# A change to a kernel

A Trainium2 kernel in raw Bass. Each change is traced through the code before it is run; then its result is given, and at the end why.

## The inputs

From the reference program:

~~~python
D_MODEL = 1024
BATCH = 1
SEQ = 512
DEPTH = 2
DEC_BATCH = 1
DEC_SEQ = 64
PAST_LEN = 512
CHUNK = 64
Q_BLOCK = 128
EPS = 1e-6
D_RNN = D_MODEL
LRU_BLOCKS = 16
LRU_BLOCK_W = D_RNN // LRU_BLOCKS
CONV_W = 4
LRU_C = 8.0
N_HEADS = 16
NOPE_DIM = 64
ROPE_DIM = 32
QK_DIM = NOPE_DIM + ROPE_DIM
V_DIM = D_MODEL // N_HEADS
Q_LORA = 384
KV_LORA = 256
ROPE_BASE = 10000.0
N_MEM = 256
MEM_HEADS = 4
MEM_HEAD_DIM = D_MODEL // MEM_HEADS
D_FF = 2816
N_EXPERTS = 8
TOP_K = 2
EXPERT_FF = 1024
N_DENSE = (DEPTH + 1) // 2
N_MOE = DEPTH // 2
SPLIT_POINTS = (D_RNN, 2 * D_RNN, 2 * D_RNN + Q_LORA, 2 * D_RNN + Q_LORA + KV_LORA,
                2 * D_RNN + Q_LORA + KV_LORA + ROPE_DIM, 2 * D_RNN + Q_LORA + KV_LORA + ROPE_DIM + D_MODEL)
IN_COLS = 2 * D_RNN + Q_LORA + KV_LORA + ROPE_DIM + 2 * D_MODEL
kernel_name = 'hybrid_rglru_mla_stream_step'
~~~

The reference program's inputs, by name, type and shape:

~~~text
x_prompt: float32 [1, 512, 1024]
x_sample: float32 [1, 64, 1024]
cache_ckv: float32 [2, 1, 512, 256]
cache_krope: float32 [2, 1, 512, 32]
cache_mem_k: float32 [2, 1, 256, 4, 256]
cache_mem_v: float32 [2, 1, 256, 4, 256]
state_lru: float32 [2, 1, 1024]
state_conv: float32 [2, 1, 3, 1024]
mem_prompt: float32 [1, 256, 1024]
norm_mix: float32 [2, 1024]
w_in: float32 [2, 1024, 4768]
conv_w: float32 [2, 4, 1024]
conv_b: float32 [2, 1024]
lru_wa: float32 [2, 16, 64, 64]
lru_ba: float32 [2, 1024]
lru_wi: float32 [2, 16, 64, 64]
lru_bi: float32 [2, 1024]
lru_lambda: float32 [2, 1024]
q_lat_norm: float32 [2, 384]
w_uq: float32 [2, 384, 1536]
kv_lat_norm: float32 [2, 256]
w_uk: float32 [2, 256, 1024]
w_uv: float32 [2, 256, 1024]
q_head_norm: float32 [2, 96]
k_head_norm: float32 [2, 96]
w_out: float32 [2, 1024, 1024]
norm_mem: float32 [2, 1024]
mem_in_norm: float32 [2, 1024]
w_mq: float32 [2, 1024, 1024]
w_mk: float32 [2, 1024, 1024]
w_mv: float32 [2, 1024, 1024]
w_mo: float32 [2, 1024, 1024]
mq_head_norm: float32 [2, 256]
mk_head_norm: float32 [2, 256]
norm_ffn: float32 [2, 1024]
ffn_w1: float32 [1, 1024, 2816]
ffn_w3: float32 [1, 1024, 2816]
ffn_w2: float32 [1, 2816, 1024]
moe_router: float32 [1, 1024, 8]
moe_router_b: float32 [1, 8]
moe_w1: float32 [1, 8, 1024, 1024]
moe_w3: float32 [1, 8, 1024, 1024]
moe_w2: float32 [1, 8, 1024, 1024]
~~~

## The kernel

This version passes the check below. Parts that the changes do not touch are left out, as marked.

~~~python
from contextlib import ExitStack
import concourse.bass as bass
from concourse import mybir
F32 = mybir.dt.float32
F32R = mybir.dt.float32r
I32 = mybir.dt.int32
U32 = mybir.dt.uint32
ALU = mybir.AluOpType
ACT = mybir.ActivationFunctionType
AX_X = mybir.AxisListType.X
P = 128
D = 1024
C = D // P
SEQ, NEW, PAST = 512, 64, 512
T = SEQ + NEW
HALF = T // 2
TT = 5
KT = 9
KEYS = SEQ + NEW + PAST
DEPTH = 2
N_HEADS, NOPE, ROPE, QK = 16, 64, 32, 96
Q_LORA, KV_LORA = 384, 256
# ... lines 23 to 28 left out
SPLITS = 3
LATE = BLOCKS - 2
EPS = 1e-6
UW = 256
UNIT = C * UW
UA = (3 + 2) * UW
CONV = 580
# ... lines 36 to 42 left out
class Tally:
    def __init__(self, engine):
        self.engine, self.base, self.cur, self.per, self.i = engine, {}, {}, {}, None
    def loop(self, turns, **per):
        yield from range(turns)
    def next(self, name):
        if self.i is None:
            self.base[name] = self.base.get(name, 0) + 1
            return Mark(self.base[name], self.base[name], None, 0)
        self.cur[name] = self.cur.get(name, 0) + 1
        k = self.base.get(name, 0) + self.cur[name]
        return Mark(k, k, self.i, self.per.get(name, 0))
# ... lines 55 to 58 left out
        for _ in range(n):
# ... lines 60 to 63 left out
    def at(self, plus=0, each=1):
        v = (self.k + plus) * each
        return v if self.i is None else self.i * (self.per * each) + v
# ... lines 67 to 109 left out
def following(b):
    return ups(b + 1)[0:3] if b + 1 < BLOCKS else downs(b)
# ... lines 112 to 129 stand in the diff
    return ap.rearrange("p (c n) -> p c n", n=UW)
def stream_step_kernel(nc, ins, outs):
    ctx = ExitStack()
    with ctx:
        top = [(nc.sbuf_base + 31) // 32 * 32]
        def at(name, shape, dt, offset):
            return nc.alloc_sbuf_tensor_at(name, shape, dt, offset=offset)
# ... lines 137 to 141 left out
        def fixed(name, shape, dt=F32):
# ... lines 143 to 145 left out
        X = fixed("X", [P, C, T])
# ... lines 147 to 149 left out
        WL0 = top[0]
# ... lines 151 to 154 left out
        ones = fixed("ones", [P, P])
# ... lines 156 to 160 left out
        nwt = fixed("nwt", [P, 6, 24])
        RK = fixed("RK", [P, 3, 24])
# ... lines 163 to 168 left out
        krs = fixed("krs", [P, KT])
# ... lines 170 to 177 left out
            def put(name, shape, dt=F32):
                t = at(name, shape, dt, o[0])
                o[0] += nbytes(shape)
                assert o[0] <= end, (name, o[0], end)
                ends[name] = o[0]
                return t
            return put
        put = region(A0, B0)
        XH, XL = put("XH", [P, C, T], F32R), put("XL", [P, C, T], F32R)
        put = region(B0, W0)
        YH, YL = put("YH", [P, C, T], F32R), put("YL", [P, C, T], F32R)
        put = region(B0, W0)
        REC, TGA = put("REC", [P, C, T]), put("TGA", [P, C, T])
        put = region(B0, W0)
        TOK = put("TOK", [P, TT, D])
        put = region(W0)
        PST = put("PST", [DEPTH * ROWS, D])
        put = region(W0)
# ... lines 196 to 206 left out
        put = region(W0)
        CQH, CQL = put("CQH", [P, 3, T], F32R), put("CQL", [P, 3, T], F32R)
# ... lines 209 to 214 left out
        put = region(A0, B0)
        ZQ = put("ZQ", [P, TT, Q_LORA])
        KR1, KR2 = put("KR1", [P, TT, ROPE]), put("KR2", [P, TT, ROPE])
        KRS = put("KRS", [P, KT, ROPE])
        put = region(rest)
# ... lines 220 to 226 stand in the diff
        put = region(A0, B0)
        KF = put("KF", [P, KT, 2, 64])
        VH, VL = put("VH", [P, KT, 2, 64], F32R), put("VL", [P, KT, 2, 64], F32R)
        KA = put("KA", [P, KT, 2, P])
        KTH, KTL = put("KTH", [P, KEYS], F32R), put("KTL", [P, KEYS], F32R)
        QSQ = [put("QSQ0", [P, T]), at("QSQ1", [P, T], F32, WL0 - 4 * (UNIT - UA))]
        AO = put("AO", [P, T])
        put = region(W0)
        MTH, MTL = put("MTH", [P, C, N_MEM], F32R), put("MTL", [P, C, N_MEM], F32R)
        GMK = put("GMK", [P, MEM_D])
        QF = put("QF", [P, 2, T])
# ... lines 238 to 246 left out
        put = region(W0)
# ... lines 248 to 251 left out
        put = region(A0, B0)
        XG = put("XG", [P, C, T])
        put = region(A0, B0)
        WH3, WL3 = put("WH3", [P, UNIT], F32R), put("WL3", [P, UNIT], F32R)
        SELT = [put("SELT0", [P, T], F32R)]
        put = region(W0)
# ... lines 258 to 286 left out
        put = region(B0 + nbytes([P, TT, D]), W0)
# ... lines 288 to 290 left out
        FINAL = [(at("YH0", [P, D], F32R, XB_AT), at("YL0", [P, D], F32R, XB_AT + 4 * D)),
                 (at("YH1", [P, D], F32R, XT_AT), at("YL1", [P, D], F32R, XT_AT + 4 * D))]
        SPLIT = [(WH[:, 0], WL[:, 0]), (WH[:, 1], WL[:, 1]), (WH3[:], WL3[:])]
# ... lines 294 to 298 left out
        ACC = ctx.enter_context(nc.psum_tensor("ACC", [P, 2, 2, 512], F32))
        TP = ctx.enter_context(nc.psum_tensor("TP", [P, 4, 512], F32))
# ... lines 301 to 305 left out
        def halves(bank_pair):
            return bank_pair[:, :, 0:HALF]
        def rows(tt):
            return NEW if tt == 4 else P
# ... lines 310 to 313 left out
        def key_tiles(tensor, kt, n=4, r=P):
# ... lines 315 to 317 left out
        def free_b(n):
            return s["b_free%d" % (n % 4)]
# ... lines 320 to 323 left out
        def _(pe):
            t = Tally(pe)
            def product(out, a, b, first=True, last=True):
                nc.tensor.matmul(out, a[0], b[0], start=first, stop=False)
                nc.tensor.matmul(out, a[0], b[1], start=False, stop=False)
                return nc.tensor.matmul(out, a[1], b[0], start=False, stop=last)
# ... lines 330 to 342 left out
            def features(source, chunks=C):
                wh, wl = (unit3(w) for w in weights())
                for m in range(2):
                    bank = open_acc()
                    for c in range(chunks):
                        for h in range(2):
                            cols = slice(h * HALF, (h + 1) * HALF)
# ... lines 350 to 384 left out
            for layer in range(DEPTH):
                norm_statistics()
                for i in t.loop(C // 2, **PER["mix", "pe"]):
# ... lines 388 to 391 left out
                    for f in range(2):
                        for gate in range(2):
                            for h in range(2):
                                bank = open_tp()
                                cols = slice(h * (CONV // 2), (h + 1) * (CONV // 2))
# ... lines 397 to 399 left out
                for n in (UW, UW, LAT - 2 * UW):
                    wh, wl = (unit3(w) for w in weights())
                    for pair in ((0, 1), (2, 3), (4,)):
                        bank = open_acc()
                        for h, tt in enumerate(pair):
                            cols = slice(tt * P, tt * P + rows(tt))
# ... lines 406 to 436 left out
                def bank_a(name):
                    n = layer * len(A_AT) + A_AT[name]
                    if n >= 2:
                        pe.wait_ge(free_a(n), n // 2)
                    return ACC[:, n % 2]
                def bank_b(name):
                    n = layer * len(B_AT) + B_AT[name]
                    if n >= 4:
                        pe.wait_ge(free_b(n), n // 4)
                    return TP[:, n % 4]
                def emptied_b(*names):
                    for name in names:
                        n = layer * len(B_AT) + B_AT[name]
                        pe.wait_ge(free_b(n), n // 4 + 1)
                def keys_and_values(wkv, pair, groups):
                    for g in groups:
                        bank = bank_a(("kv", pair, g))
                        for k, kt in enumerate(((0, 1, 2, 3), (5, 6, 7, 8), (4,))[g]):
                            cols, r = slice(key_col(kt), key_col(kt) + rows(kt)), rows(kt)
                            for c in range(2):
# ... lines 457 to 470 stand in the diff
                    for n, tiles in enumerate(((0, 1, 2, 3), (5, 6, 7, 4), (8,))):
                        bank = bank_b(("kt", head, n))
                        for kt in tiles:
                            at0 = key_col(kt) - key_col(min(tiles))
# ... lines 475 to 487 stand in the diff
                    def prompt(bank, h, tt):
                        cols, n = slice(tt * P, (tt + 1) * P), (tt + 1) * P
                        product(bank[:, h, 0:n], (qh[:, cols], ql[:, cols]), (KTH[:, 0:n], KTL[:, 0:n]), True, False)
                        return nc.tensor.matmul(bank[:, h, n - P:n], MK[0:1, 0:P], MK[0:1, P:2 * P], start=False, stop=True)
                    pe.wait_ge(s["q_lo"], layer * N_HEADS + head + 1)
                    emptied_b(*(("kt", head, n) for n in range(3)))
# ... lines 494 to 498 left out
                    mm.then_inc(s["a_ready"], 1)
                    bank = bank_a(("s23", head))
                    prompt(bank, 0, 2)
                    prompt(bank, 1, 3).then_inc(s["a_ready"], 1)
                def turn_probabilities(head, n, blocks):
# ... lines 504 to 506 left out
                    mm.then_inc(s["b_ready"], 1)
                def turn_first(head):
                    pe.wait_ge(s["p01"], layer * N_HEADS + head + 1)
                    turn_probabilities(head, 0, [P01[0], P01[1][:, 0:P], P01[1][:, P:2 * P]])
                    bank = bank_b(("t", head, 1))
                    for k in (1, 2, 3, 4, 0):
                        kt = k + 4
                        a0 = key_col(kt) - SEQ
                        turn = nc.tensor.matmul if k == 1 else nc.tensor.transpose
                        mm = turn(bank[0:rows(kt), k * NEW:(k + 1) * NEW], P0[:, a0:a0 + rows(kt)], ident[0:NEW, 0:NEW])
                    mm.then_inc(s["b_ready"], 1)
                def turn_second(head):
                    pe.wait_ge(s["p23"], layer * N_HEADS + head + 1)
                    turn_probabilities(head, 2, [P23[0][:, k * P:(k + 1) * P] for k in range(3)])
                    turn_probabilities(head, 3, [P23[1][:, k * P:(k + 1) * P] for k in range(4)])
# ... lines 522 to 537 stand in the diff
                wq, wkv = attention_weights()
                keys_and_values(wkv, 0, (0, 1, 2))
# ... lines 540 to 545 stand in the diff
                    scores(even)
# ... lines 547 to 568 stand in the diff
                    features((YH, YL))
                norm_statistics()
                pe.wait_ge(s["mem_normed"], t.next("mem_normed").n)
# ... lines 572 to 579 left out
                for i in t.loop(2, **PER["mem", "pe"]):
                    for head in range(2):
                        for kv in range(2):
                            wh, wl = (unit3(w) for w in weights())
                            bank = open_acc()
                            for mt in range(2):
                                cols = slice(mt * P, (mt + 1) * P)
# ... lines 587 to 610 left out
                        for tt in range(4):
                            for dc in range(2):
                                cols = slice(tt * P, (tt + 1) * P)
# ... lines 614 to 665 left out
                else:
# ... lines 667 to 755 left out
                    def back_to_tokens(j):
                        high, low = FINAL[j]
                        for tt in range(TT):
# ... lines 759 to 761 left out
                            for h in range(2):
                                out, mine = ACC[0:rows(tt), n % 2, h, :], SELT[j][:, tt * P:tt * P + rows(tt)]
# ... lines 764 to 782 left out
        def _(act):
            t = Tally(act)
            fn = nc.scalar.activation
            def split_high(n=UNIT):
                m = t.next("unit")
                k = m.slot(2)
                act.wait_ge(s["landed%d" % k], m.use(2, LANDED))
                fn(WH[:, k, 0:n], RAW[:, k, 0:n], ACT.Copy).then_inc(s["w_hi"], 1)
# ... lines 791 to 830 left out
            for layer in range(DEPTH):
# ... lines 832 to 873 left out
                for c in range(3):
                    turned_acc(lambda b: [(CQH[:, c, 0:SEQ], b[:, 0, :], q_gain[c]), (CQH[:, c, SEQ:T], b[:, 1, 0:NEW], q_gain[c])])
                for c in range(2):
                    turned_acc(lambda b: [(CKH[:, c, 0:SEQ], b[:, 0, :]), (CKH[:, c, SEQ:T], b[:, 1, 0:NEW])])
                for c in range(2):
                    turned(lambda b: [(CKH[:, c, T:KEYS], b)])
# ... lines 880 to 886 stand in the diff
                    n = layer * len(A_AT) + A_AT["kv", pair, g]
                    if pair and g == 0:
                        act.wait_ge(s["v_lo"], layer * PAIRS + pair)
                    act.wait_ge(s["a_ready"], n + 1)
                    bank, kt = ACC[:, n % 2], (0, 5, 4)[g]
                    if kt == 4:
                        fn(VF(4, 1, NEW), bank[0:NEW, 0, P:2 * P], ACT.Copy)
                        fn(key_tiles(KF, 4, 1, NEW), bank[0:NEW, 0, 0:P], ACT.Copy).then_inc(free_a(n), 1)
                    else:
                        kv = bank.rearrange("p h (t n) -> p (h t) n", n=UW)
                        if kt == 0:
                            fn(VF(0, 4).rearrange("p (t n) -> p t n", n=P), kv[:, :, P:UW], ACT.Copy)
                        else:
                            fn(VF(5, 1), kv[:, 0, P:UW], ACT.Copy)
                            fn(VF(6, 3).rearrange("p (t n) -> p t n", n=P), kv[:, 1:4, P:UW], ACT.Copy)
                        fn(KF[:, kt:kt + 4].rearrange("p t a b -> p t (a b)"), kv[:, :, 0:P], ACT.Copy).then_inc(free_a(n), 1)
                    act.wait_ge(free_a(n), n // 2 + 1)
                def keys_squared(pair):
                    if pair:
                        act.wait_ge(s["b_ready"], layer * len(B_AT) + B_AT["kt", 2 * pair - 1, 2] + 1)
                    fn(KA[:, :, :, 0:NOPE], KF[:], ACT.Square).then_inc(s["k_sq"], 1)
# ... lines 908 to 914 stand in the diff
                def queries_high(head):
                    n = layer * len(A_AT) + A_AT["q", head]
                    act.wait_ge(free_a(n), n // 2 + 1)
                    fn(QT[head % 2][0][:], SQ[:], ACT.Copy).then_inc(s["q_hi"], 1)
                def high(name, parts):
                    n = layer * len(B_AT) + B_AT[name]
                    act.wait_ge(s["b_ready"], n + 1)
                    for out, src in parts(TP[:, n % 4]):
                        ins_ = fn(out, src, ACT.Copy)
                    ins_.then_inc(s["b_hi"], 1)
                def keys_high(head):
                    high(("kt", head, 0), lambda b: [(KTH[:, 0:SEQ], b)])
                    high(("kt", head, 1), lambda b: [(KTH[:, SEQ:SEQ + 448], b[:, 0:448])])
                    high(("kt", head, 2), lambda b: [(KTH[:, SEQ + 448:KEYS], b[:, 0:P])])
# ... lines 929 to 936 stand in the diff
                def exponentials(name, parts):
                    n = layer * len(A_AT) + A_AT[name]
                    bank, q0 = ACC[:, n % 2], 24 + 16 * (name[1] % 2)
                    act.wait_ge(s["s_max"], t.next("s_max").n)
                    for out, h, at0, width, tt, total in parts:
# ... lines 942 to 949 left out
                def divided(head):
                    act.wait_ge(s["r23"], layer * N_HEADS + head + 1)
                    fn(P23[0][:], P23[0][:], ACT.Copy, scale=sm[:, 34:35])
                    fn(P23[1][:], P23[1][:], ACT.Copy, scale=sm[:, 35:36]).then_inc(s["p23"], 1)
                def mixed_high(tile):
                    act.wait_ge(s["mix_sum"], PAIRS * layer + tile + 1)
                    fn(YH[:, tile, :], AO[:], ACT.Copy, scale=0.25).then_inc(s["mix_hi"], 1)
# ... lines 957 to 962 left out
                for head in range(2):
                    queries_squared(head)
                    queries_high(head)
                values_high(0)
                keys_high(0)
                for p in range(PAIRS):
                    even, odd, more = 2 * p, 2 * p + 1, p + 1 < PAIRS
# ... lines 970 to 995 stand in the diff
                        queries_squared(odd + 2)
                        queries_high(odd + 2)
                        keys_high(even + 2)
                split_high()
                mixed_high(PAIRS - 1)
# ... lines 1001 to 1010 left out
                for i in t.loop(2, **PER["mem", "act"]):
                    for head in range(2):
# ... lines 1013 to 1017 left out
                        for mt in range(2):
                            fn(QF[:, mt, 0:MEM_D], MF[:, mt, :], ACT.Square, accum_out=sm[:, mt:mt + 1]).then_inc(s["mk_sq"], 1)
# ... lines 1020 to 1026 left out
                        for dc in range(2):
                            emptied(t.next("acc"))
                            fn((SQ, SQT)[dc][:], QF[:, dc, :], ACT.Square).then_inc(s["mq_sq"], 1)
# ... lines 1030 to 1134 left out
        def _(dve):
            t = Tally(dve)
            v = nc.vector
            def step(ins_):
                ins_.then_inc(s["dve_step"], 1)
                dve.wait_ge(s["dve_step"], t.next("dve_step").n)
# ... lines 1141 to 1168 left out
            def rsqrt(n, buffer=nwt):
                x, y, q = (buffer[:, k, 0:n] for k in (0, 2, 1))
                step(v.tensor_scalar(y.bitcast(I32), x.bitcast(I32), -0.5, 1597463007.0, ALU.mult, ALU.add))
                for _ in range(3):
                    step(v.scalar_tensor_tensor(out=q, in0=x, scalar=-0.5, in1=y, op0=ALU.mult, op1=ALU.mult))
                    step(v.tensor_tensor(q, q, y, ALU.mult))
                    step(v.scalar_tensor_tensor(out=y, in0=q, scalar=1.5, in1=y, op0=ALU.add, op1=ALU.mult))
# ... lines 1176 to 1222 left out
            def marker(name):
                k = ("w_free", "params", "lam_abs", "lam", "mc_free", "mq_lo", "outc", "state_rows", "rk").index(name)
                return v.memset(nwt[:, 5, k:k + 1], 0.0)
# ... lines 1226 to 1243 left out
            for layer in range(DEPTH):
# ... lines 1245 to 1378 left out
                half = ROPE // 2
# ... lines 1380 to 1385 left out
                v.tensor_tensor(KRS[:], rp[:], rp[:], ALU.mult).then_inc(s["krs"], 1)
                dve.wait_ge(s["krs"], layer + 1)
# ... lines 1388 to 1399 left out
                step(v.tensor_scalar(RSTD[:], RSTD[:], nwt[:, 4, 0:1], None, ALU.mult))
                v.memset(RK[:], 1.0)
                v.memset(KA[:], 0.0)
                v.memset(VF(4, 1), 0.0)
# ... lines 1404 to 1414 stand in the diff
                    if head:
                        dve.wait_ge(s["q_lo"], layer * N_HEADS + head)
                    dve.wait_ge(s["q_sq"], layer * N_HEADS + head + 1)
                    v.tensor_tensor(a2(SQ[:]), halves(ACC[:, n % 2]), a2(RSTD[:]), ALU.mult).then_inc(free_a(n), 1)
                def queries_low(head):
                    dve.wait_ge(s["q_hi"], layer * N_HEADS + head + 1)
                    high, low = QT[head % 2]
                    v.tensor_tensor(low[:], SQ[:], high[:].bitcast(F32), ALU.subtract).then_inc(s["q_lo"], 1)
                def low(name, parts):
                    n = layer * len(B_AT) + B_AT[name]
                    dve.wait_ge(s["b_hi"], t.next("b_hi").n)
                    lows(parts(TP[:, n % 4])).then_inc(free_b(n), 1)
                def keys_low(head):
                    low(("kt", head, 0), lambda b: [(KTL[:, 0:SEQ], b, KTH[:, 0:SEQ])])
# ... lines 1429 to 1449 stand in the diff
                def maxima(head):
                    def negative(r, a, b):
# ... lines 1452 to 1456 left out
                    dve.wait_ge(s["a_ready"], n + 1)
# ... lines 1458 to 1466 left out
                    dve.wait_ge(s["a_ready"], n + 1)
# ... lines 1468 to 1478 left out
                    v.tensor_scalar(P0[:], P0[:], sm[0:NEW, 36:37], None, ALU.mult).then_inc(s["p01"], 1)
                def reciprocals_second(head):
# ... lines 1481 to 1495 stand in the diff
                def mixed_low(tile):
                    dve.wait_ge(s["mix_hi"], PAIRS * layer + tile + 1)
# ... lines 1498 to 1508 stand in the diff
                    maxima(even)
                    if p:
# ... lines 1511 to 1540 stand in the diff
                w_region_free()
                output_projection(base + R_NMEM)
                dve.wait_ge(s["mem_in"], 32 * (layer + 1))
                dve.wait_ge(s["mem_sq"], 2 * (layer + 1))
                step(v.tensor_scalar(nwt[:, 0, 0:2], sm[:, 0:2], 1.0 / D, EPS, ALU.mult, ALU.add))
# ... lines 1546 to 1552 left out
                marker("mc_free").then_inc(s["mc_free"], 1)
# ... lines 1554 to 1660 left out
                else:
# ... lines 1662 to 1764 left out
                    def gated(b):
                        dve.wait_ge(s["m_th"], b + 1)
                        step(v.scalar_tensor_tensor(out=HT[:], in0=HT[:], scalar=1.0, in1=pairs(ACC[:, 0]), op0=ALU.add, op1=ALU.mult))
                        if b:
                            dve.wait_ge(s["m_gb"], b)
                        v.scalar_tensor_tensor(out=HG[:], in0=HT[:], scalar=0.5, in1=pairs(ACC[:, 1]), op0=ALU.mult, op1=ALU.mult)\
                            .then_inc(s["m_gated"], 1)
# ... lines 1772 to 1775 left out
                    def out_low(j):
                        high, low = FINAL[j]
# ... lines 1778 to 1812 left out
        def _(pool):
# ... lines 1814 to 1850 left out
            for layer in range(DEPTH):
# ... lines 1852 to 1856 left out
                for gate, name in enumerate(("lru_wa", "lru_wi")):
                    w = ins[name][layer].rearrange("(c two) i j -> two i c j", two=2)
                    for half in range(2):
                        load(BD[half * 64:half * 64 + 64, gate, :, half * 64:half * 64 + 64], w[half]).then_inc(s["blocks_in"], 16)
                if layer == 0:
                    nc.gpsimd.memset(ZT[:], 0.0).then_inc(s["zeros"], 1)
                    pool.wait_ge(s["zeros"], 1)
                    for k in range(BLOCKS // 4):
                        load(XS[k * 4 * P:(k + 1) * 4 * P, :].rearrange("(p t) (a n) -> p (t a) n", p=P, n=256),
                             ZT[:, :].unsqueeze(1).to_broadcast([P, 16, 256])).then_inc(s["cleared"], 16)
                    load(YS[LATE * P:BLOCKS * P, :].rearrange("(p t) (a n) -> p (t a) n", p=P, n=256),
                         ZT[:, :].unsqueeze(1).to_broadcast([P, 8, 256])).then_inc(s["cleared"], 16)
# ... lines 1869 to 1871 left out
                load(rp[:, TT:KT, :], ins["cache_krope"][layer, 0].rearrange("(t p) d -> p t d", p=P)).then_inc(s["past_in"], 16)
# ... lines 1873 to 1877 left out
                kv = slice(Q_LORA, Q_LORA + KV_LORA)
                load(outs["new_ckv_p"][layer, 0].rearrange("(t p) d -> p t d", p=P), Z[:, 0:4, kv]).then_inc(s["latents_out"], 16)
                load(outs["new_ckv_s"][layer, 0], Z[0:NEW, 4, kv]).then_inc(s["latents_out"], 16)
                pool.wait_ge(s["rotated"], layer + 1)
                load(outs["new_krope_p"][layer, 0].rearrange("(t p) d -> p t d", p=P), rp[:, 0:4, :]).then_inc(s["latents_out"], 16)
                load(outs["new_krope_s"][layer, 0], rp[0:NEW, 4, :]).then_inc(s["latents_out"], 16)
                tt_ = nc.gpsimd.tensor_tensor
# ... lines 1885 to 1904 stand in the diff
                        tt_(KA[:, :, head, NOPE:QK], rp[:], by(ROPE), ALU.mult)
                        tt_(KA[:, :, head, QK:QK + half], rp[:, :, half:ROPE], by(half), ALU.mult)
                        ins_ = tt_(KA[:, :, head, QK + half:P], rp[:, :, 0:half], by(half), ALU.mult)
                    ins_.then_inc(s["ka"], 1)
                def values_low():
# ... lines 1910 to 1919 stand in the diff
                load(GMK[:], ins["mk_head_norm"][layer].partition_broadcast(P)).then_inc(s["mem_in"], 16)
                for head in range(MEM_HEADS):
# ... lines 1922 to 1931 left out
                if layer == 1:
# ... lines 1933 to 1937 left out
                    for tt in range(TT):
                        pool.wait_ge(s["xn"], tt + 1)
                        for k in range(TOP_K):
                            pool.indirect_dma_start(out=XS[:, :], out_offset=bass.IndirectOffsetOnAxis(ap=PSI[0:rows(tt), k, tt:tt + 1], axis=0),
                                                    in_=XN[0:rows(tt), tt, :], in_offset=None).then_inc(s["disp"], 16)
# ... lines 1943 to 1976 left out
        def _(sp):
# ... lines 1978 to 1986 left out
            def columns(w, at0, n=UW, tiles=C):
                cols = slice(at0, at0 + n) if isinstance(at0, int) else bass.ds(at0, n)
                unit((lambda raw: unit3(raw)[:, 0:tiles, 0:n], rows_of(w)[:, :, cols]))
            GREC = 2 * D + LAT
            for layer in range(DEPTH):
# ... lines 1992 to 1997 left out
                for i in t.loop(4, unit=2):
                    for group in range(2):
                        uq = ins["w_uq"][layer].rearrange("(c p) (h n) -> p c h n", p=P, n=QK)
                        q = lambda raw: raw[:, 0:768].rearrange("p (c h n) -> p c h n", c=3, h=2)
                        kv = lambda raw: raw[:, 768:1280].rearrange("p (c n) -> p c n", c=2)
# ... lines 2003 to 2071 left out
    half = 16
# ... lines 2073 to 2076 left out
    rows = _np.concatenate([_np.ones((64, 576)), cos, cos, sin, -sin])
# ... lines 2078 to 2092 left out
    for name, shape in _OUTS:
# ... lines 2094 to 2097 left out
~~~

## The check

Each version is built for the chip and then run in the instruction-level simulator with its race detector on. The run must end, and the outputs must be finite and agree with the reference within bounds. A version can fail by a data race, a semaphore race, a deadlock, NaN or inf, wrong values, a read of memory that it has not written, or a refusal by the build. The simulator fills memory that was never written with NaN and refuses most reads of bytes that still belong to an earlier tile.

## Change 1, to the kernel above

~~~diff
--- before.py
+++ after.py
@@ -112,18 +112,19 @@
 PAIRS = N_HEADS // 2
 def attention_order():
     a = [("kv", 0, g) for g in range(3)] + [("q", 0), ("q", 1)]
-    b = [("qs", 0)] + [("kt", 0, n) for n in range(3)]
+    b = [("qs", 0), ("qs", 1)] + [("kt", 0, n) for n in range(3)]
     for p in range(PAIRS):
         even, odd, more = 2 * p, 2 * p + 1, p + 1 < PAIRS
         a += [("s01", even), ("s23", even)]
-        a += [("kv", p + 1, g) for g in range(3)] if more else []
+        a += [("kv", p + 1, g) for g in range(3)] + [("q", even + 2)] if more else []
         a += [("s01", odd), ("s23", odd)]
-        a += [("q", even + 2), ("q", odd + 2)] if more else []
+        a += [("q", odd + 2)] if more else []
         b += [("kt", odd, n) for n in range(3)]
-        b += [("t", even, n) for n in range(4)] + [("pv", even, n) for n in range(2)]
+        b += [("t", even, n) for n in range(4)] + [("pv", even)]
+        b += [("qs", even + 2)] if more else []
         b += [("t", odd, n) for n in range(4)]
-        b += [("qs", p + 1)] + [("kt", even + 2, n) for n in range(3)] if more else []
-        b += [("pv", odd, n) for n in range(2)]
+        b += [("kt", even + 2, n) for n in range(3)] + [("qs", odd + 2)] if more else []
+        b += [("pv", odd), ("pvs", p)]
     return {k: n for n, k in enumerate(a)}, {k: n for n, k in enumerate(b)}
 A_AT, B_AT = attention_order()
 def unit3(ap):
@@ -220,7 +221,7 @@
         QT = [(put("QTH0", [P, T], F32R), put("QTL0", [P, T], F32R)),
               tuple(at(name, [P, T], F32R, WL0 + 4 * (k * UNIT + UA)) for k, name in enumerate(("QTH1", "QTL1")))]
         PTH, PTL = put("PTH", [P, 13, P], F32R), put("PTL", [P, 13, P], F32R)
-        PSH, PSL = put("PSH", [P, TT, NEW], F32R), put("PSL", [P, TT, NEW], F32R)
+        PSH, PSL = put("PSH", [P, TT, 2 * NEW], F32R), at("PSL", [P, TT, 2 * NEW], F32R, WL0 - 4 * (2 * UNIT - UA))
         P23 = put("P2", [P, 3 * P]), put("P3", [P, 4 * P])
         P01 = SQT[:, 0:P], SQT[:, P:3 * P]
         P0 = put("P0", [NEW, T])
@@ -457,14 +458,16 @@
                                 mm = product(bank[0:r, k // 2, (k % 2) * UW:(k % 2 + 1) * UW], (CKH[:, c, cols], CKL[:, c, cols]),
                                              (wkv[0][:, c, :], wkv[1][:, c, :]), c == 0, c == 1)
                         mm.then_inc(s["a_ready"], 1)
+                def query_half(wq, head, bank, h):
+                    cols = slice(h * HALF, (h + 1) * HALF)
+                    for c in range(3):
+                        mm = product(bank[:, h, 0:HALF], (wq[0][:, c, head % 2, :], wq[1][:, c, head % 2, :]),
+                                     (CQH[:, c, cols], CQL[:, c, cols]), c == 0, c == 2)
+                    return mm
                 def queries(wq, head):
                     bank = bank_a(("q", head))
-                    for c in range(3):
-                        for h in range(2):
-                            cols = slice(h * HALF, (h + 1) * HALF)
-                            mm = product(bank[:, h, 0:HALF], (wq[0][:, c, head % 2, :], wq[1][:, c, head % 2, :]),
-                                         (CQH[:, c, cols], CQL[:, c, cols]), c == 0, c == 2)
-                    mm.then_inc(s["a_ready"], 1)
+                    query_half(wq, head, bank, 0)
+                    query_half(wq, head, bank, 1).then_inc(s["a_ready"], 1)
                 def turn_keys(head):
                     if head % 2 == 0:
                         pe.wait_ge(s["ka"], layer * PAIRS + head // 2 + 1)
@@ -475,13 +478,12 @@
                             mm = nc.tensor.transpose(bank[:, at0:at0 + rows(kt)], KA[0:rows(kt), kt, head % 2, :],
                                                      ident[0:rows(kt), 0:rows(kt)])
                         mm.then_inc(s["b_ready"], 1)
-                def query_squares(pair):
-                    bank = bank_b(("qs", pair))
-                    for j in range(2):
-                        pe.wait_ge(s["q_sq"], layer * N_HEADS + 2 * pair + j + 1)
-                        for tt in range(TT):
-                            mm = nc.tensor.matmul(bank[0:rows(tt), j * TT + tt:j * TT + tt + 1], QSQ[j][0:QK, tt * P:tt * P + rows(tt)],
-                                                  ones[0:QK, 0:1], start=True, stop=True)
+                def query_squares(head):
+                    bank = bank_b(("qs", head))
+                    pe.wait_ge(s["q_sq"], layer * N_HEADS + head + 1)
+                    for tt in range(TT):
+                        mm = nc.tensor.matmul(bank[0:rows(tt), tt:tt + 1], QSQ[head % 2][0:QK, tt * P:tt * P + rows(tt)],
+                                              ones[0:QK, 0:1], start=True, stop=True)
                     mm.then_inc(s["b_ready"], 1)
                 def scores(head):
                     qh, ql = QT[head % 2]
@@ -522,16 +524,18 @@
                 def weighted_values(head):
                     if head % 2 == 0:
                         pe.wait_ge(s["v_lo"], layer * PAIRS + head // 2 + 1)
-                    emptied_b(*(("t", head, n) for n in range(4)))
-                    bank = bank_b(("pv", head, 0))
+                    emptied_b(*(("t", head, n) for n in (0, 2, 3)))
+                    bank = bank_b(("pv", head))
                     for j in range(4):
                         mm = product(bank[:, j * P:SEQ], tuple(v[:, j, :, :].rearrange("p a b -> p (a b)") for v in (VH, VL)),
                                      tuple(p[:, 4 * j:3 * j + 4, :].rearrange("p a b -> p (a b)") for p in (PTH, PTL)), j == 0, j == 3)
                     mm.then_inc(s["b_ready"], 1)
-                    bank = bank_b(("pv", head, 1))
+                def sample_values(pair):
+                    emptied_b(*(("t", 2 * pair + j, 1) for j in range(2)))
+                    bank = bank_b(("pvs", pair))
                     for k in (1, 2, 3, 4, 0):
                         n = rows(k + 4)
-                        mm = product(bank[:, 0:NEW], tuple(v[0:n, k + 4, :, :].rearrange("p a b -> p (a b)") for v in (VH, VL)),
+                        mm = product(bank[:, 0:2 * NEW], tuple(v[0:n, k + 4, :, :].rearrange("p a b -> p (a b)") for v in (VH, VL)),
                                      (PSH[0:n, k, :], PSL[0:n, k, :]), k == 1, k == 0)
                     mm.then_inc(s["b_ready"], 1)
                 pe.wait_ge(s["acc_free"], t.last("acc", 2))
@@ -540,6 +544,7 @@
                 queries(wq, 0)
                 queries(wq, 1)
                 query_squares(0)
+                query_squares(1)
                 turn_keys(0)
                 for p in range(PAIRS):
                     even, odd, more = 2 * p, 2 * p + 1, p + 1 < PAIRS
@@ -547,22 +552,24 @@
                     turn_keys(odd)
                     if more:
                         wq, wkv = attention_weights()
-                        keys_and_values(wkv, p + 1, (0, 1))
+                        keys_and_values(wkv, p + 1, (0, 1, 2))
+                        queries(wq, even + 2)
                     turn_first(even)
                     turn_second(even)
-                    if more:
-                        keys_and_values(wkv, p + 1, (2,))
                     scores(odd)
                     weighted_values(even)
                     if more:
-                        queries(wq, even + 2)
+                        query_squares(even + 2)
+                        bank = bank_a(("q", odd + 2))
+                        query_half(wq, odd + 2, bank, 0)
                     turn_first(odd)
                     turn_second(odd)
                     if more:
-                        queries(wq, odd + 2)
-                        query_squares(p + 1)
+                        query_half(wq, odd + 2, bank, 1).then_inc(s["a_ready"], 1)
                         turn_keys(even + 2)
+                        query_squares(odd + 2)
                     weighted_values(odd)
+                    sample_values(p)
                 pe.wait_ge(s["mixed"], 8 * (layer + 1))
                 for i in t.loop(2, **PER["out", "pe"]):
                     features((YH, YL))
@@ -880,7 +887,7 @@
                 act.wait_ge(s["latents_out"], 64 * (layer + 1))
                 def values_high(pair):
                     if pair:
-                        act.wait_ge(s["b_ready"], layer * len(B_AT) + B_AT["pv", 2 * pair - 1, 1] + 1)
+                        act.wait_ge(s["b_ready"], layer * len(B_AT) + B_AT["pvs", pair - 1] + 1)
                     fn(key_tiles(VH, 0, 6), VF(0, 6), ACT.Copy)
                     fn(key_tiles(VH, 6, 3), VF(6, 3), ACT.Copy).then_inc(s["v_hi"], 1)
                 def keys_out(pair, g):
@@ -908,7 +915,7 @@
                 def queries_squared(head):
                     n = layer * len(A_AT) + A_AT["q", head]
                     if head >= 2:
-                        act.wait_ge(s["b_ready"], layer * len(B_AT) + B_AT["qs", head // 2 - 1] + 1)
+                        act.wait_ge(s["b_ready"], layer * len(B_AT) + B_AT["qs", head - 2] + 1)
                     act.wait_ge(s["a_ready"], n + 1)
                     fn(QSQ[head % 2][0:QK, :].rearrange("p (a b) -> p a b", a=2), halves(ACC[0:QK, n % 2]), ACT.Square)\
                         .then_inc(s["q_sq"], 1)
@@ -929,8 +936,9 @@
                 def first_high(head):
                     high(("t", head, 0), lambda b: [(PTH[:, 0, :], b[:, 0:P]),
                                                     (PTH[:, 1:5:3, :], b[:, P:3 * P].rearrange("p (a b) -> p a b", a=2))])
-                    high(("t", head, 1), lambda b: [(PSH[0:NEW, 0, :], b[0:NEW, 0:NEW]),
-                                                    (PSH[:, 1:TT, :], b[:, NEW:TT * NEW].rearrange("p (a b) -> p a b", a=4))])
+                    mine = slice(head % 2 * NEW, head % 2 * NEW + NEW)
+                    high(("t", head, 1), lambda b: [(PSH[0:NEW, 0, mine], b[0:NEW, 0:NEW]),
+                                                    (PSH[:, 1:TT, mine], b[:, NEW:TT * NEW].rearrange("p (a b) -> p a b", a=4))])
                 def second_high(head):
                     high(("t", head, 2), lambda b: [(PTH[:, 2:9:3, :], b[:, 0:3 * P].rearrange("p (a b) -> p a b", a=3))])
                     high(("t", head, 3), lambda b: [(PTH[:, 3:13:3, :], b.rearrange("p (a b) -> p a b", a=4))])
@@ -970,26 +978,23 @@
                     if p:
                         values_high(p)
                     softmax(even)
+                    keys_high(odd)
+                    divided(even)
                     if p:
                         mixed_high(p - 1)
-                    divided(even)
-                    keys_high(odd)
                     if more:
-                        keys_out(p + 1, 0)
-                    if p + 2 < PAIRS:
-                        split_high(UA)
-                    if more:
-                        keys_out(p + 1, 1)
+                        for g in range(3):
+                            keys_out(p + 1, g)
+                        keys_squared(p + 1)
+                        queries_squared(even + 2)
                     first_high(even)
                     second_high(even)
                     if more:
-                        keys_out(p + 1, 2)
-                        keys_squared(p + 1)
+                        queries_high(even + 2)
+                    if p + 2 < PAIRS:
+                        split_high(UA)
                     softmax(odd)
                     divided(odd)
-                    if more:
-                        queries_squared(even + 2)
-                        queries_high(even + 2)
                     first_high(odd)
                     second_high(odd)
                     if more:
@@ -1404,11 +1409,13 @@
                 v.memset(KF[:], 0.0).then_inc(s["keys_clear"], 1)
                 dve.wait_ge(s["gatt"], 4 * (layer + 1))
                 dve.wait_ge(s["latents_out"], 64 * (layer + 1))
-                def key_roots():
-                    dve.wait_ge(s["k_sum"], t.next("k_sum").n)
-                    step(v.tensor_scalar(RK[:, 0, 0:2 * KT], RK[:, 0, 0:2 * KT], 1.0 / QK, EPS, ALU.mult, ALU.add))
-                    rsqrt(2 * KT, RK)
-                    marker("rk").then_inc(s["rk"], 1)
+                def key_sums(pair):
+                    n = 2 * KT
+                    dve.wait_ge(s["k_sq"], layer * PAIRS + pair + 1)
+                    if pair:
+                        dve.wait_ge(s["ka"], layer * PAIRS + pair)
+                    v.tensor_reduce(RK[:, 0, 0:n], KA[:, :, :, 0:NOPE].rearrange("p t h n -> p (t h) n"), AX_X, ALU.add)\
+                        .then_inc(s["k_sum"], 1)
                 def queries_scaled(head):
                     n = layer * len(A_AT) + A_AT["q", head]
                     a2 = lambda ap: ap.rearrange("p (a b) -> p a b", a=2)
@@ -1429,21 +1436,22 @@
                     low(("kt", head, 1), lambda b: [(KTL[:, SEQ:SEQ + 448], b[:, 0:448], KTH[:, SEQ:SEQ + 448])])
                     low(("kt", head, 2), lambda b: [(KTL[:, SEQ + 448:KEYS], b[:, 0:P], KTH[:, SEQ + 448:KEYS])])
                 def first_low(head):
+                    mine = slice(head % 2 * NEW, head % 2 * NEW + NEW)
                     low(("t", head, 0), lambda b: [(PTL[:, 0, :], b[:, 0:P], PTH[:, 0, :]),
                                                    (PTL[:, 1:5:3, :], b[:, P:3 * P].rearrange("p (a b) -> p a b", a=2), PTH[:, 1:5:3, :])])
-                    low(("t", head, 1), lambda b: [(PSL[0:NEW, 0, :], b[0:NEW, 0:NEW], PSH[0:NEW, 0, :]),
-                                                   (PSL[:, 1:TT, :], b[:, NEW:TT * NEW].rearrange("p (a b) -> p a b", a=4), PSH[:, 1:TT, :])])
+                    low(("t", head, 1), lambda b: [(PSL[0:NEW, 0, mine], b[0:NEW, 0:NEW], PSH[0:NEW, 0, mine]),
+                                                   (PSL[:, 1:TT, mine], b[:, NEW:TT * NEW].rearrange("p (a b) -> p a b", a=4), PSH[:, 1:TT, mine])])
                 def second_low(head):
                     low(("t", head, 2), lambda b: [(PTL[:, 2:9:3, :], b[:, 0:3 * P].rearrange("p (a b) -> p a b", a=3), PTH[:, 2:9:3, :])])
                     low(("t", head, 3), lambda b: [(PTL[:, 3:13:3, :], b.rearrange("p (a b) -> p a b", a=4), PTH[:, 3:13:3, :])])
-                def query_scales(pair):
-                    n = layer * len(B_AT) + B_AT["qs", pair]
+                def query_means(head):
+                    n, at0 = layer * len(B_AT) + B_AT["qs", head], head % 2 * TT
+                    bank = TP[:, n % 4]
                     dve.wait_ge(s["b_ready"], n + 1)
-                    bank = TP[:, n % 4, 0:2 * TT].rearrange("p (j t) -> p j t", j=2)
-                    means = nwt[:, 0, 0:2 * TT].rearrange("p (j t) -> p j t", j=2)
-                    v.tensor_scalar(means[:, :, 0:4], bank[:, :, 0:4], 1.0 / QK, EPS, ALU.mult, ALU.add)
-                    v.tensor_scalar(means[0:NEW, :, 4:5], bank[0:NEW, :, 4:5], 1.0 / QK, EPS, ALU.mult, ALU.add).then_inc(free_b(n), 1)
+                    v.tensor_scalar(nwt[:, 0, at0:at0 + 4], bank[:, 0:4], 1.0 / QK, EPS, ALU.mult, ALU.add)
+                    v.tensor_scalar(nwt[0:NEW, 0, at0 + 4:at0 + 5], bank[0:NEW, 4:5], 1.0 / QK, EPS, ALU.mult, ALU.add).then_inc(free_b(n), 1)
                     dve.wait_ge(free_b(n), n // 4 + 1)
+                def query_scales():
                     rsqrt(2 * TT)
                     step(v.tensor_scalar(sm[:, 24:56].rearrange("p (j t) -> p j t", j=2)[:, :, 0:TT],
                                          nwt[:, 2, 0:2 * TT].rearrange("p (j t) -> p j t", j=2), QK ** -0.5, None, ALU.mult))
@@ -1481,15 +1489,21 @@
                     n = layer * len(A_AT) + A_AT["s23", head]
                     dve.wait_ge(free_a(n), n // 2 + 1)
                     v.reciprocal(sm[:, 34:36], sm[:, 18:20]).then_inc(s["r23"], 1)
+                def gated(tile, half, cols, n, src):
+                    mine = slice(half * 64, half * 64 + 64)
+                    return v.scalar_tensor_tensor(out=AO[mine, cols], in0=TGA[mine, tile, cols], scalar=1.0, in1=TP[mine, n % 4, src],
+                                                  op0=ALU.add, op1=ALU.mult)
                 def head_output(head):
-                    tile, mine = head // 2, slice(head % 2 * 64, head % 2 * 64 + 64)
-                    for k, (cols, width) in enumerate(((slice(0, SEQ), SEQ), (slice(SEQ, T), NEW))):
-                        n = layer * len(B_AT) + B_AT["pv", head, k]
-                        dve.wait_ge(s["b_ready"], n + 1)
-                        v.scalar_tensor_tensor(out=AO[mine, cols], in0=TGA[mine, tile, cols], scalar=1.0, in1=TP[mine, n % 4, 0:width],
-                                               op0=ALU.add, op1=ALU.mult).then_inc(free_b(n), 1)
+                    n = layer * len(B_AT) + B_AT["pv", head]
+                    dve.wait_ge(s["b_ready"], n + 1)
+                    gated(head // 2, head % 2, slice(0, SEQ), n, slice(0, SEQ)).then_inc(free_b(n), 1)
+                def sample_output(pair):
+                    n = layer * len(B_AT) + B_AT["pvs", pair]
+                    dve.wait_ge(s["b_ready"], n + 1)
+                    gated(pair, 0, slice(SEQ, T), n, slice(0, NEW))
+                    gated(pair, 1, slice(SEQ, T), n, slice(NEW, 2 * NEW)).then_inc(free_b(n), 1)
                 def gated_sum(tile):
-                    n = layer * len(B_AT) + B_AT["pv", 2 * tile + 1, 1]
+                    n = layer * len(B_AT) + B_AT["pvs", tile]
                     dve.wait_ge(free_b(n), n // 4 + 1)
                     v.scalar_tensor_tensor(out=AO[:], in0=AO[:], scalar=2.0, in1=REC[:, tile, :], op0=ALU.mult, op1=ALU.add)\
                         .then_inc(s["mix_sum"], 1)
@@ -1498,11 +1512,14 @@
                     v.scalar_tensor_tensor(out=YL[:, tile, :], in0=AO[:], scalar=0.25, in1=YH[:, tile, :].bitcast(F32),
                                            op0=ALU.mult, op1=ALU.subtract).then_inc(s["mixed"], 1)
                 split_low(UA)
-                for head in range(2):
-                    queries_scaled(head)
-                    queries_low(head)
-                key_roots()
-                query_scales(0)
+                key_sums(0)
+                queries_scaled(0)
+                queries_low(0)
+                queries_scaled(1)
+                queries_low(1)
+                query_means(0)
+                query_means(1)
+                query_scales()
                 keys_low(0)
                 for p in range(PAIRS):
                     even, odd, more = 2 * p, 2 * p + 1, p + 1 < PAIRS
@@ -1511,30 +1528,34 @@
                         gated_sum(p - 1)
                     divide_first(even)
                     reciprocals_second(even)
+                    keys_low(odd)
                     if p:
                         mixed_low(p - 1)
-                    keys_low(odd)
+                    if more:
+                        key_sums(p + 1)
+                        queries_scaled(even + 2)
                     first_low(even)
+                    second_low(even)
+                    if more:
+                        queries_low(even + 2)
+                    maxima(odd)
+                    head_output(even)
                     if p + 2 < PAIRS:
                         split_low(UA)
-                    second_low(even)
-                    maxima(odd)
                     divide_first(odd)
                     reciprocals_second(odd)
                     if more:
-                        key_roots()
-                    head_output(even)
-                    if more:
-                        queries_scaled(even + 2)
-                        queries_low(even + 2)
+                        query_means(even + 2)
                     first_low(odd)
                     second_low(odd)
                     if more:
                         queries_scaled(odd + 2)
                         queries_low(odd + 2)
-                        query_scales(p + 1)
                         keys_low(even + 2)
+                        query_means(odd + 2)
+                        query_scales()
                     head_output(odd)
+                    sample_output(p)
                 split_low()
                 gated_sum(PAIRS - 1)
                 mixed_low(PAIRS - 1)
@@ -1885,20 +1906,19 @@
                 def step(ins_):
                     ins_.then_inc(s["pool_step"], 1)
                     pool.wait_ge(s["pool_step"], t.next("pool_step").n)
-                def assemble_keys():
-                    pool.wait_ge(s["k_sq"], t.next("k_sq").n)
-                    v, n, half = nc.gpsimd, 2 * KT, ROPE // 2
-                    x, y = (RK[:, k, 0:n] for k in (0, 2))
-                    step(v.tensor_tensor(KA[:, :, :, 0:32], KA[:, :, :, 0:32], KA[:, :, :, 32:64], ALU.add))
-                    step(v.tensor_tensor(KA[:, :, :, 0:16], KA[:, :, :, 0:16], KA[:, :, :, 16:32], ALU.add))
-                    step(v.tensor_tensor(KA[:, :, :, 0:8], KA[:, :, :, 0:8], KA[:, :, :, 8:16], ALU.add))
-                    step(v.tensor_tensor(KA[:, :, :, 0:4], KA[:, :, :, 0:4], KA[:, :, :, 4:8], ALU.add))
-                    step(v.tensor_tensor(KA[:, :, :, 0:2], KA[:, :, :, 0:2], KA[:, :, :, 2:4], ALU.add))
-                    both = x.rearrange("p (t h o) -> p t h o", h=2, o=1)
-                    step(v.tensor_tensor(both, KA[:, :, :, 0:1], KA[:, :, :, 1:2], ALU.add))
+                def assemble_keys(pair):
+                    n, half, y = 2 * KT, ROPE // 2, RK[:, 2, 0:2 * KT]
+                    v, x, q = nc.gpsimd, RK[:, 0, 0:n], RK[:, 1, 0:n]
+                    pool.wait_ge(s["k_sum"], layer * PAIRS + pair + 1)
                     both = x.rearrange("p (t h) -> p t h", h=2)
-                    v.tensor_tensor(both, both, krs[:, :].unsqueeze(2).to_broadcast([P, KT, 2]), ALU.add).then_inc(s["k_sum"], 1)
-                    pool.wait_ge(s["rk"], t.next("rk").n)
+                    step(v.tensor_tensor(both, both, krs[:, :].unsqueeze(2).to_broadcast([P, KT, 2]), ALU.add))
+                    step(v.tensor_scalar(x, x, 1.0 / QK, EPS, ALU.mult, ALU.add))
+                    step(v.tensor_scalar(y.bitcast(I32), x.bitcast(I32), -0.5, 1597463007.0, ALU.mult, ALU.add))
+                    for _ in range(3):
+                        step(v.tensor_tensor(q, x, y, ALU.mult))
+                        step(v.tensor_tensor(q, q, y, ALU.mult))
+                        step(v.tensor_scalar(q, q, -0.5, 1.5, ALU.mult, ALU.add))
+                        step(v.tensor_tensor(y, q, y, ALU.mult))
                     for head in range(2):
                         by = lambda n: y.rearrange("p (t h) -> p t h", h=2)[:, :, head:head + 1].to_broadcast([P, KT, n])
                         tt_(KA[:, :, head, 0:NOPE], KF[:, :, head, :], by(NOPE), ALU.mult)
@@ -1910,10 +1930,10 @@
                     pool.wait_ge(s["v_hi"], t.next("v_hi").n)
                     tt_(key_tiles(VL, 0, 6), VF(0, 6), key_tiles(VH, 0, 6).bitcast(F32), ALU.subtract)
                     tt_(key_tiles(VL, 6, 3), VF(6, 3), key_tiles(VH, 6, 3).bitcast(F32), ALU.subtract).then_inc(s["v_lo"], 1)
-                assemble_keys()
-                for i in t.loop(N_HEADS // 2 - 1, v_hi=1, k_sq=1, pool_step=6, rk=1):
+                assemble_keys(0)
+                for p in range(1, PAIRS):
                     values_low()
-                    assemble_keys()
+                    assemble_keys(p)
                 values_low()
                 pool.wait_ge(s["w_free"], 4 * layer + 3)
                 load(MEM[:], ins["mem_prompt"][0].rearrange("(t p) d -> p t d", p=P)).then_inc(s["mem_in"], 16)
~~~

### Trace

1. The hunks, in order.
- `attention_order`: one "qs" per head, one "pv" per head, a new ("pvs", p); ("q", even+2) now precedes the odd scores.
- `PSH`/`PSL` widen to [P, 5, 128]. `PSL` moves to `WL0 - 4 * (2 * UNIT - UA)`.
- PE: `query_half`, per-head `query_squares`, `sample_values`, a new issue order.
- ACT: waits renamed to "pvs" and "qs" head-2; halves of `PSH`; `split_high(UA)` later.
- DVE: `key_sums` replaces `key_roots`; `query_means`; `gated`/`sample_output`; a new order.
- Pool: the key rsqrt moves there, with semaphores `k_sum` and `pool_step`.

2. Bank numbering. List a has 5 + 7·9 + 4 = 72 entries, and b has 5 + 7·19 + 14 = 152. For p=0, PE opens on B: kt1 ×3, t0 ×4, pv0, qs2, t1 ×4, kt2 ×3, qs3, pv1, pvs0. List b has the same order. On A: s01, s23, kv ×3, q2, s01, s23, q3, as in a. The numbers agree.

3. Does the B ring deadlock? t odd 3 reuses the bank of qs even+2, which `query_means(even + 2)` frees. DVE reaches it after `reciprocals_second(odd)`, before any `first_low(odd)`, and it needs only PE's earlier qs. t odd 2 needs pv even, freed by `head_output(even)`, which is earlier still. pv odd needs kt even+2 group 0, freed by `keys_low(even + 2)`, before `head_output(odd)`. There is no cycle here.

4. The A ring. q even+2 needs kv group 1 freed by ACT `keys_out`, which follows `keys_high(odd)`, whose transposes PE has already issued. s23 odd needs `queries_scaled(even + 2)`, which DVE issues before `first_low(even)`; its `q_sq` comes from ACT before `first_high(even)`. q odd+2 takes the bank of s01 odd; the odd scores precede it and softmax(odd) does not need q odd+2. The last trip, p=7, skips all `more` work on all engines. This closes for the printed lines.

5. `b_hi` order. ACT: `keys_high(odd)`, first/second even, first/second odd, `keys_high(even+2)`. DVE's lows follow that order, so `t.next("b_hi")` pairs correctly.

6. Keys. `key_sums` waits `k_sq` for pair+1 and, after pair 0, `ka` ≥ layer·8+pair, so Pool has finished with `RK`. Pool waits `k_sum` before it overwrites `KA`. ACT's next square waits for the odd key transposes, which followed `ka`. `RK[:, 1]` is Pool's own scratch and each dependent operation is stepped. All operands are SBUF. The arithmetic is the mean plus eps followed by three Newton steps, as in `rsqrt`. The removed `rk` wait guarded a DVE write that no longer exists.

7. Queries. `queries_high(even + 2)` overwrites QT[0] after the q bank was filled, and that fill follows `scores(even)` on PE, where matmuls complete in order. `SQ` for odd+2 waits `q_lo`. The score scales at `sm` 24:29 and 40:45 are rewritten only after the `b_hi` of t odd, past ACT's odd exponentials. Closed.

8. Sample values. Even heads write columns 0:64 and odd heads 64:128. The product puts head 0's values on partitions 0:64 and head 1's on 64:128. `gated(pair, 1, …, slice(NEW, 2 * NEW))` takes the correct quarter. The later `def gated(b)` comes after the attention of its layer, and the name is defined anew at each layer.

9. Where is `PSL`? QSQ1 at `WL0 - 4 * (UNIT - UA)` indicates that `WH` [P,2,2048] ends at WL0. PSL starts 2816 floats before WL0, at float 4096−2816 = 1280 = UA of WH slot 0. It occupies 1280:1920, within the slot. `split_high(UA)` writes only 0:1280, so the attention units split with it do not touch it.

10. Does anything write the whole slot while `PSL` is alive? After the pair loop ACT runs `split_high()`, with n=UNIT, before `mixed_high(PAIRS - 1)`. It waits only for `s["landed%d" % k]`, then writes `WH[:, k, 0:2048]`. With k=0 it covers PSL. ACT's previous work is `second_high(15)`, which waits b_ready of ("t", 15, 3). PE issues `weighted_values(15)` and then `sample_values(7)` after that, and the latter reads `PSL[0:n, k, :]`. DVE's `first_low(15)` write of PSL is not implied by t3 either, as t3 reuses another bank.

11. Could `landed` order it? The slot's previous unit is pair 6's, consumed by PE in trip p=5. SP's wait lines are left out, but nothing printed makes the loading of the output unit depend on pair 7's sample product. The old aliases were safe: QSQ1 is last read by `query_squares(15)`, before t 15; the WL tails are written by `split_low()`, after DVE's `head_output(15)`. PSL is the first tail in WH that is still read after t 15.

12. Which k is it? Attention uses 8 units, so the next one has the parity of the first. Before attention, layer 0 has the mix loop (four trips, even) and the latents `for n in (UW, UW, LAT - 2 * UW)` (three). The total is odd, so the first attention unit is in slot 1, as is the following output unit. In layer 0 slot 0 is refilled by a later unit, after `mixed_high(7)`, which follows `mix_sum`, `gated_sum(7)` and pvs 7. Layer 0 closes.

13. Layer 1. Layer 0's remaining units are 8 in attention, 4 in the output projection (two trips of two), the memory loop of two trips, 4 more for `w_mo` (two trips of two), and the dense feed-forward. The last is left out; 11 gate and 11 up column blocks plus four column blocks per row group would be even. Then layer 0 consumes an odd number of units, layer 1's attention starts in slot 0, and its output unit does too. There k=0: `split_high()` overwrites PSL without order against the PE read and the DVE write.

14. Weighing. Deadlock, scales and keys close. The one open place is PSL in WH slot 0, against the full `split_high()` at the end of layer 1's attention. It depends on the unit parity, partly in left-out lines, but the count points to slot 0 in one of the two layers. The forecast is an SBUF race between ACT's split and the last pair's PSL accesses.

Verdict before the run: it fails with a data race (chance of passing: 36 in 100).

### Result

The version failed with a data race.

~~~text
RaceCondition: Single-core race (core 0)
WRITE(WH_51) without proper synchronization with prior op WRITE(PSL_110) which is DVE instruction #2438, but this WRITE is only synchronized with DVE instructions through #2435.
Prior Instruction I-27358 : DVE TensorTensor wait:S[b_hi]>=222 out=[dt.float32r@PSL_110_set+64:[[640, 64], [1, 64]]] in=[dt.float32@TP_set+1536:[[2048, 64], [1, 64]], dt.float32@PSH_109_set+64:[[640, 64], [1, 64]]] op=AluOpType.subtract 
Current Instruction I-21817 : ACT Activation wait:S[landed0]>=5280 out=[dt.float32r@WH_51_set:[[4096, 128], [1, 2048]]] in=[dt.float32@RAW_50_set:[[4096, 128], [1, 2048]], 0, 1, 0] func=ActivationFunctionType.Copy  update:S[w_hi]++1
~~~

## Trying a fix

Steps 10 and 13 found it: `WH_51` is written by layer 1's full `split_high()` behind only `landed0`, while `PSL_110` is `first_low(15)`'s write (`b_hi>=222`, group 1, columns from 64). ACT needs the last pair's `pvs` completion, which also covers PE's read.

~~~diff
--- before.py
+++ after.py
@@ -1002,4 +1002,5 @@
                         queries_high(odd + 2)
                         keys_high(even + 2)
+                act.wait_ge(s["b_ready"], layer * len(B_AT) + B_AT["pvs", PAIRS - 1] + 1)
                 split_high()
                 mixed_high(PAIRS - 1)
~~~

`sample_values(7)` waits for `first_low(15)` through `emptied_b`, and its last product raises `b_ready` to the new count, so both the DVE write and the PE read precede the split. PE's path there needs only earlier ACT and DVE work, so no cycle closes; swapping the split behind `mixed_high` alone would have met `split_low()` waiting in front of `gated_sum`. The remaining risk is a fault later in layer 1 that this race hid. Chance of passing: 90 in 100.

The patched version passed the check.

The run confirms that ordering the full split after `pvs` clears the reported race, and the check reports no other fault behind it; the patched version was not run on a chip. The patch cures the fault. It also holds that split in layer 0, where by step 12's unit count, which rests partly on left-out lines, no wait is needed. The forecast's remark on `split_low()` guesses at its left-out lines.

## Why change 1 failed

The deciding rule is the message's: two writes to the same bytes by different engines need a synchronising path. Before the change no such path was needed here, since `put` placed `PSL` in `region(rest)`; the start of `rest` is on a left-out line, but that version passes the check, and the place is taken to lie outside `WH`.

A chip is exposed too (not run): the Trainium skill's architecture page calls unsynchronised concurrent access to the same memory a real hazard.

The trace in hindsight. Steps 9 and 10 decided it: the tail at 1280:1920 and the full `split_high()` behind only a `landed` wait. Recounts agree: 72 and 152 list entries, offset 4096−2816 = 1280.

Steps 12 and 13 rested on left-out lines for the unit parity, step 13 also on a guess about the feed-forward blocks. `landed0` together with `b_hi` 222 settles slot 0 in layer 1. Step 11's question about unseen SP waits is settled as well: no ordering came through `landed0`. The PE read that the trace paired with the DVE write is ordered by the same wait in the patched version.

To carry over. When a buffer moves into the unused tail of a rotating weight slot, find the next full-length write to the slot after the short ones, and check that some path orders it after the buffer's last writer and reader. Check also that the buffer's first write is ordered after the slot's previous full-length use. Do both in every layer, since slot parity can change between layers.
